# A change to a kernel

A Trainium2 kernel in Tile. Each change is traced through the code before it is run; then its result is given, and at the end why.

## The inputs

From the reference program:

~~~python
D_MODEL = 1024
BATCH = 1
SEQ = 256
DEPTH = 2
HGRN_HEADS = 8
HGRN_EXPAND = 128
HGRN_VDIM = 128
HGRN_KEY_WIDTH = HGRN_HEADS * HGRN_EXPAND
HGRN_VAL_WIDTH = HGRN_HEADS * HGRN_VDIM
HGRN_SCALE = HGRN_EXPAND ** -0.5
CHUNK = 64
F_MIN = 1e-6
CONV_CH = D_MODEL
CONV_K = 3
D_FF = 2816
N_EXPERTS = 8
TOP_K = 2
EPS = 1e-6
N_DENSE = (DEPTH + 1) // 2
N_MOE = DEPTH // 2
IN_SPLITS = (HGRN_KEY_WIDTH, HGRN_KEY_WIDTH, HGRN_VAL_WIDTH, HGRN_VAL_WIDTH,
             CONV_CH, CONV_CH, CONV_CH, D_MODEL, D_MODEL)
IN_WIDTH = sum(IN_SPLITS)
kernel_name = "hgrn2_shortconv_gated_merge_moe"
_drawn_inputs = setup_inputs
def setup_inputs(seed: int = 0) -> dict:
    key = jax.random.key(seed)
    ks = jax.random.split(key, 20)
    nrm = lambda k, shape, fan_in: jax.random.normal(k, shape, jnp.float32) * (fan_in ** -0.5)
    gain = lambda k, shape: 1.0 + 0.05 * jax.random.normal(k, shape, jnp.float32)
    return {
        "x": jax.random.normal(ks[0], (BATCH, SEQ, D_MODEL), jnp.float32),
        "w_in": nrm(ks[1], (DEPTH, D_MODEL, IN_WIDTH), D_MODEL),
        "lower_bounds": 0.1 * jax.random.normal(ks[2], (DEPTH, HGRN_KEY_WIDTH), jnp.float32),
        "hgrn_norm_w": gain(ks[3], (DEPTH, HGRN_VDIM)),
        "conv_w": nrm(ks[4], (DEPTH, CONV_K, CONV_CH), CONV_K),
        "w_proj_hgrn": nrm(ks[5], (DEPTH, HGRN_VAL_WIDTH, D_MODEL), HGRN_VAL_WIDTH),
        "w_proj_conv": nrm(ks[6], (DEPTH, CONV_CH, D_MODEL), CONV_CH),
        "w_out": nrm(ks[7], (DEPTH, D_MODEL, D_MODEL), D_MODEL),
        "norm_mix": gain(ks[8], (DEPTH, D_MODEL)),
        "norm_ffn": gain(ks[9], (DEPTH, D_MODEL)),
        "dense_w1": nrm(ks[10], (N_DENSE, D_MODEL, D_FF), D_MODEL),
        "dense_w3": nrm(ks[11], (N_DENSE, D_MODEL, D_FF), D_MODEL),
        "dense_w2": nrm(ks[12], (N_DENSE, D_FF, D_MODEL), D_FF),
        "router_w": nrm(ks[13], (N_MOE, D_MODEL, N_EXPERTS), D_MODEL),
        "expert_w1": nrm(ks[14], (N_MOE, N_EXPERTS, D_MODEL, D_FF), D_MODEL),
        "expert_w3": nrm(ks[15], (N_MOE, N_EXPERTS, D_MODEL, D_FF), D_MODEL),
        "expert_w2": nrm(ks[16], (N_MOE, N_EXPERTS, D_FF, D_MODEL), D_FF),
        "final_norm": gain(ks[17], (D_MODEL,)),
    }
def setup_inputs(seed=0):
    import zlib
    import numpy as np
    out = dict(_drawn_inputs(seed))
    spreads = {}
    factors = {'lower_bounds': 4.987}
    for name, (base, spread) in spreads.items():
        noise = np.random.default_rng([zlib.crc32(name.encode()), seed]).standard_normal(out[name].shape)
        drawn = base * np.exp(spread * noise) if base else spread * noise
        out[name] = __import__('jax').numpy.asarray(drawn.astype(out[name].dtype))
    for name, factor in factors.items():
        out[name] = (out[name] * factor).astype(out[name].dtype)
    return out
~~~

## The kernel

This version passes the check below.

~~~python
from contextlib import ExitStack, nullcontext
import concourse.bass as bass
import concourse.tile as tile
from concourse import mybir
from concourse._compat import with_exitstack
from concourse.masks import make_identity
F32 = mybir.dt.float32
F32R = mybir.dt.float32r
I32 = mybir.dt.int32
AF = mybir.ActivationFunctionType
ALU = mybir.AluOpType
AX = mybir.AxisListType
D = 1024
KT = D // 128
S = 256
TT = S // 128
H = 8
NL = 2
FF = 2816
NE = 8
EPS = 1e-6
F_MIN = 1e-6
QSCALE = 128 ** -0.5
FCH = [(c, min(512, FF - c)) for c in range(0, FF, 512)]
@with_exitstack
def trunk_kernel(ctx: ExitStack, tc: tile.TileContext, x, w_in, lower_bounds, hgrn_norm_w, conv_w,
                 w_proj_hgrn, w_proj_conv, w_out, norm_mix, norm_ffn, dense_w1, dense_w3,
                 dense_w2, router_w, expert_w1, expert_w3, expert_w2, final_norm, out):
    nc = tc.nc
    PS = bass.MemoryType.PSUM
    consts = ctx.enter_context(tc.tile_pool(name="consts", bufs=1))
    raws = ctx.enter_context(tc.tile_pool(name="raws", bufs=4))
    his = ctx.enter_context(tc.tile_pool(name="his", bufs=3))
    los = ctx.enter_context(tc.tile_pool(name="los", bufs=2))
    big = ctx.enter_context(tc.tile_pool(name="big", bufs=1))
    small = ctx.enter_context(tc.tile_pool(name="small", bufs=2))
    psum = ctx.enter_context(tc.tile_pool(name="psum", bufs=2, space=PS))
    def bc_row(ap1d, n):
        return bass.AP(tensor=ap1d.tensor, offset=ap1d.offset, ap=[[0, 128], [1, n]])
    def split(src, hi, lo):
        nc.scalar.activation(hi, src, AF.Copy)
        nc.vector.tensor_tensor(lo, src, hi.bitcast(F32), op=ALU.subtract)
    ring = {"raw": [None], "lo": [None], "once": [], "n": {"raw": 0, "lo": 0}, "fine": 0, "order": []}
    def from_ring(kind, pool, shape, dt):
        if kind == "raw" and ring["once"]:
            tag = ring["once"].pop(0)
        else:
            slots_ = ring[kind]
            tag = slots_[ring["n"][kind] % len(slots_)]
            ring["n"][kind] += 1
        if tag is None:
            return pool.tile(shape, dt, tag=kind, name="w" + kind)
        return big.tile(shape, dt, tag=tag, name="w" + kind)
    def wload(src2d, k0, nk, c0, ncol):
        ap = src2d[k0 * 128:(k0 + nk) * 128, c0:c0 + ncol].rearrange("(k p) c -> p k c", p=128)
        r = from_ring("raw", raws, [128, nk, ncol], F32)
        nc.sync.dma_start(r, ap)
        hi = his.tile([128, nk, ncol], F32R, tag="hi", name="whi")
        lo = from_ring("lo", los, [128, nk, ncol], F32R)
        order = ring["order"].pop(0) if ring["order"] else (None, None)
        step = 512 if ring["fine"] else nk * ncol
        ring["fine"] = max(ring["fine"] - 1, 0)
        rf, hf, lf = (a.rearrange("p k c -> p (k c)") for a in (r, hi, lo))
        for k in range(0, nk * ncol, step):
            ks = slice(k, k + step)
            with behind(order[0]):
                nc.scalar.activation(hf[:, ks], rf[:, ks], AF.Copy)
            with behind(order[1]):
                nc.vector.tensor_tensor(lf[:, ks], rf[:, ks], hf[:, ks].bitcast(F32), op=ALU.subtract)
        return hi, lo
    def behind(ins):
        return nullcontext() if ins is None else tc.issue_after(ins.ins)
    def ORDER(a, d):
        return [(None, None), (None, None), (None, d), (a, d)]
    beside = []
    def tick():
        while beside:
            try:
                next(beside[0])
                return
            except StopIteration:
                beside.pop(0)
    def flush(left=0):
        while len(beside) > left:
            tick()
    def mm_cols(src2d, c0, ncol, hh, hl):
        nct = ncol // 128
        ps = psum.tile([128, nct, S], F32, tag="mm", name="psb")
        nh = (KT * ncol + 2047) // 2048
        per = KT // nh
        for half in range(nh):
            wh, wl = wload(src2d, half * per, per, c0, ncol)
            for k in range(per):
                kt = half * per + k
                for ct in range(nct):
                    cs = slice(ct * 128, ct * 128 + 128)
                    first = kt == 0 and ct % 2 == 0
                    last = kt == KT - 1
                    o = ps[:, ct, :]
                    nc.tensor.matmul(o, wh[:, k, cs], hh[:, kt, :], start=first, stop=False,
                                     skip_group_check=True)
                    nc.tensor.matmul(o, wh[:, k, cs], hl[:, kt, :], start=False, stop=False,
                                     skip_group_check=True)
                    nc.tensor.matmul(o, wl[:, k, cs], hh[:, kt, :], start=False, stop=last,
                                     skip_group_check=True)
            tick()
        return ps
    def mm_toks(src2d, c0, hh, hl):
        ps = psum.tile([128, TT, 512], F32, tag="mm", name="psa")
        for half in range(2):
            wh, wl = wload(src2d, half * 4, 4, c0, 512)
            for k in range(4):
                kt = half * 4 + k
                for t in range(TT):
                    ts = slice(t * 128, t * 128 + 128)
                    o = ps[:, t, :]
                    nc.tensor.matmul(o, hh[:, kt, ts], wh[:, k, :], start=kt == 0, stop=False)
                    nc.tensor.matmul(o, hh[:, kt, ts], wl[:, k, :], start=False, stop=False)
                    nc.tensor.matmul(o, hl[:, kt, ts], wh[:, k, :], start=False, stop=kt == KT - 1)
            tick()
        return ps
    xt = consts.tile([128, TT, D], F32, name="xt")
    xsrc = x[0].rearrange("(t p) d -> p t d", p=128)
    prow = consts.tile([104, 128], F32, name="prow")
    nc.sync.dma_start(xt[:, 0, :], xsrc[:, 0, :])
    nc.sync.dma_start(xt[:, 1, :], xsrc[:, 1, :])
    LB, CONV, MIX, FFN_, FIN = 0, 16, 64, 80, 96
    nc.sync.dma_start(prow[LB:CONV, :], lower_bounds.rearrange("l (h k) -> (l h) k", k=128))
    nc.sync.dma_start(prow[CONV:MIX, :], conv_w.rearrange("l j (c p) -> (l j c) p", p=128))
    nc.sync.dma_start(prow[MIX:FFN_, :], norm_mix.rearrange("l (c p) -> (l c) p", p=128))
    nc.sync.dma_start(prow[FFN_:FIN, :], norm_ffn.rearrange("l (c p) -> (l c) p", p=128))
    nc.sync.dma_start(prow[FIN:104, :], final_norm.rearrange("(c p) -> c p", p=128))
    ident = consts.tile([128, 128], F32, name="ident")
    make_identity(nc, ident)
    mhalf = consts.tile([128, 2 * H], F32, name="mhalf")
    nc.vector.memset(mhalf, -0.5)
    msq = consts.tile([128, 2, TT], F32, name="msq")
    rstd = consts.tile([128, TT], F32, name="rstd")
    def square(t, dh, junk):
        cs = slice(dh * 512, dh * 512 + 512)
        nc.scalar.activation(junk[:, t, cs], xt[:, t, cs], AF.Square, scale=1.0 / 32,
                             accum_out=msq[:, dh, t:t + 1])
    def make_rstd():
        nc.vector.scalar_tensor_tensor(rstd, msq[:, 0, :], EPS, msq[:, 1, :], op0=ALU.add, op1=ALU.add)
        nc.gpsimd.tensor_tensor(rstd, rstd, mhalf[:, 0:TT], op=ALU.pow)
    def big8(tag, shape, dt=F32):
        return big.tile(shape, dt, tag=tag, name=tag)
    def normed(h):
        ring["fine"] = 4
        make_rstd()
        d = nc.vector.tensor_scalar(h[:, 0, :], xt[:, 0, :], rstd[:, 0:1], None, op0=ALU.mult)
        a = nc.scalar.activation(h[:, 1, :], xt[:, 1, :], AF.Copy, scale=rstd[:, 1:2])
        ring["order"] = ORDER(a, d)
    h0 = big8("tokA", [128, TT, D])
    for t in range(TT):
        for dh in range(2):
            square(t, dh, h0)
    normed(h0)
    pcp = psum.tile([128, 512], F32, tag="o", name="pcp")
    nc.tensor.transpose(pcp[:, 0:104], prow, ident[0:104, 0:104])
    pcol = consts.tile([128, 104], F32, name="pcol")
    nc.vector.tensor_copy(pcol, pcp[:, 0:104])
    def to_cols(src, tags, w=None):
        hh, hl = (big8(tag, [128, KT, S], F32R) for tag in tags)
        for j in range(KT // 2):
            ps = psum.tile([128, 2, S], F32, tag="so"[j % 2], name="pst")
            for i in range(2):
                kt = 2 * j + i
                for t in range(TT):
                    nc.tensor.transpose(ps[:, i, t * 128:t * 128 + 128],
                                        src[:, t, kt * 128:kt * 128 + 128], ident)
            if w is None:
                split(ps, hh[:, 2 * j:2 * j + 2, :], hl[:, 2 * j:2 * j + 2, :])
            else:
                for i in range(2):
                    kt = 2 * j + i
                    scaled_split(ps[:, i, :], pcol[:, w + kt:w + kt + 1], hh[:, kt, :], hl[:, kt, :])
        return hh, hl
    def scaled_split(src, wcol, hi, lo):
        nc.scalar.activation(hi, src, AF.Copy, scale=wcol)
        return nc.vector.scalar_tensor_tensor(lo, src, wcol, hi.bitcast(F32), op0=ALU.mult, op1=ALU.subtract)
    mix0 = to_cols(h0, ("hlA", "hlB"), MIX)
    lb = consts.tile([128, NL, H], F32, name="lb")
    om = consts.tile([128, NL, H], F32, name="om")
    l0, l1 = pcol[:, 0:8], pcol[:, 8:16]
    sm = consts.tile([128, 6, H], F32, name="sm")
    mx, e0, e1, sinv, s0, s1 = (sm[:, i, :] for i in range(6))
    nc.vector.tensor_tensor(mx, l0, l1, op=ALU.max)
    nc.vector.tensor_tensor(e0, l0, mx, op=ALU.subtract)
    nc.vector.tensor_tensor(e1, l1, mx, op=ALU.subtract)
    nc.scalar.activation(sm[:, 1:3, :], sm[:, 1:3, :], AF.Exp)
    nc.vector.tensor_tensor(sinv, e0, e1, op=ALU.add)
    nc.vector.reciprocal(sinv, sinv)
    nc.vector.tensor_tensor(s0, e0, sinv, op=ALU.mult)
    nc.vector.tensor_tensor(s1, e1, sinv, op=ALU.mult)
    nc.vector.tensor_tensor(lb[:, 0, :], s0, s0, op=ALU.subtract)
    nc.vector.tensor_tensor(lb[:, 1, :], s0, s1, op=ALU.add)
    nc.vector.tensor_tensor(lb[:, 1, :], lb[:, 1, :], s0, op=ALU.subtract)
    nc.vector.tensor_scalar(om, lb, -1.0, 1.0, op0=ALU.mult, op1=ALU.add)
    lt = consts.tile([128, NE, NE], F32, name="lt")
    nc.gpsimd.memset(lt, 1.0)
    nc.gpsimd.affine_select(out=lt, in_=lt, pattern=[[1, NE], [-1, NE]], compare_op=ALU.is_ge,
                            fill=0.0, base=-1, channel_multiplier=0)
    up = consts.tile([128, 128], F32, name="up")
    nc.gpsimd.memset(up, 1.0)
    nc.gpsimd.affine_select(out=up, in_=up, pattern=[[1, 128]], compare_op=ALU.is_ge, fill=0.0,
                            base=-1, channel_multiplier=-1)
    ones = consts.tile([128, 128], F32, name="ones")
    nc.gpsimd.memset(ones, 1.0)
    iota = consts.tile([128, 128], F32, name="iota")
    nc.gpsimd.iota(iota, pattern=[[1, 128]], base=0, channel_multiplier=0,
                   allow_small_or_imprecise_dtypes=True)
    bmask = consts.tile([128, 32, 4], F32, name="bmask")
    nc.gpsimd.memset(bmask, 1.0)
    nc.gpsimd.affine_select(out=bmask, in_=bmask, pattern=[[-4, 32], [0, 4]], compare_op=ALU.is_ge,
                            fill=0.0, base=0, channel_multiplier=1)
    nc.gpsimd.affine_select(out=bmask, in_=bmask, pattern=[[4, 32], [1, 4]], compare_op=ALU.is_ge,
                            fill=0.0, base=0, channel_multiplier=-1)
    levels = [4, 8, 16, 32, 64]
    masks = {}
    for m in levels[:3]:
        mk = consts.tile([128, 64 // m, m], F32, name=f"mask{m}")
        nc.gpsimd.memset(mk, 1.0)
        nc.gpsimd.affine_select(out=mk, in_=mk, pattern=[[-2 * m, 64 // m], [0, m]],
                                compare_op=ALU.is_ge, fill=0.0, base=0, channel_multiplier=1)
        nc.gpsimd.affine_select(out=mk, in_=mk, pattern=[[2 * m, 64 // m], [0, m]],
                                compare_op=ALU.is_ge, fill=0.0, base=m - 1, channel_multiplier=-1)
        masks[m] = mk
    def scores(fc, kk, qq, st):
        mul = lambda o, a, b: nc.vector.tensor_tensor(o, a, b, op=ALU.mult)
        rc = big8("bu", [128, 2, 1024])
        for g in range(2):
            fl, kf, qf = (a[g].rearrange("p h t -> p (h t)") for a in (fc, kk, qq))
            f4, k4, q4, r4 = (a.rearrange("p (b r) -> p b r", r=4) for a in (fl, kf, qf, rc[:, g]))
            mul(f4[:, :, 0], f4[:, :, 0], f4[:, :, 1])
            mul(f4[:, :, 3], f4[:, :, 3], f4[:, :, 2])
            yield
            nc.vector.reciprocal(r4[:, 0:128, 1:4], f4[:, 0:128, 1:4])
            yield
            nc.vector.reciprocal(r4[:, 128:256, 1:4], f4[:, 128:256, 1:4])
            yield
            mul(k4[:, :, 0], k4[:, :, 0], f4[:, :, 1])
            mul(k4[:, :, 2:4], k4[:, :, 2:4], r4[:, :, 2:4])
            mul(q4[:, :, 0], q4[:, :, 0], r4[:, :, 1])
            mul(q4[:, :, 2:4], q4[:, :, 2:4], f4[:, :, 2:4])
            yield
            for t in range(TT):
                ts = slice(t * 128, t * 128 + 128)
                ps = psum.tile([128, 4, 128], F32, tag="s", name="psd")
                for i in range(4):
                    nc.tensor.matmul(ps[:, i, :], kk[g][:, i, ts], qq[g][:, i, ts], start=i == 0, stop=True,
                                     skip_group_check=True)
                for i in range(4):
                    nc.vector.copy_predicated(st[g][t][:, i, :].rearrange("p (b r) -> p b r", r=4),
                                              bmask.bitcast(I32),
                                              ps[:, i, :].rearrange("p (b r) -> p b r", r=4))
            mul(k4, k4, f4[:, :, 3:4].to_broadcast([128, 256, 4]))
            mul(q4, q4, f4[:, :, 0:1].to_broadcast([128, 256, 4]))
            mul(f4[:, :, 0:1], f4[:, :, 0:1], f4[:, :, 3:4])
            yield
            for m in levels:
                nb = 64 // m
                for t in range(TT):
                    ps = psum.tile([128, 4, nb, m], F32, tag="s", name="psl")
                    qv = qq[g][:, :, t * 128:t * 128 + 128].rearrange("p h (b r) -> p h b r", r=2 * m)
                    sv = st[g][t].rearrange("p h (b r) -> p h b r", r=2 * m)
                    if m >= 32:
                        for b in range(nb):
                            rows = slice(2 * m * b, 2 * m * b + m)
                            for i in range(4):
                                nc.tensor.matmul(ps[rows, i, b, :], kk[g][:, i, t * 128 + 2 * m * b:t * 128 + 2 * m * b + m],
                                                 qv[:, i, b, m:2 * m], start=i == 0, stop=True,
                                                 skip_group_check=True)
                            nc.scalar.activation(sv[rows, :, b, m:2 * m], ps[rows, :, b, :], AF.Copy)
                        continue
                    for i in range(4):
                        nc.tensor.matmul(ps[:, i], kk[g][:, i, t * 128:t * 128 + 128],
                                         qv[:, i, :, m:2 * m], start=i == 0, stop=True,
                                         skip_group_check=True)
                    for i in range(4):
                        nc.vector.copy_predicated(sv[:, i, :, m:2 * m], masks[m].bitcast(I32), ps[:, i])
                n2 = 1024 // (2 * m)
                tv, kv, qv = (a.rearrange("p (b r) -> p b r", r=2 * m) for a in (fl, kf, qf))
                ta, tb = tv[:, :, 0:1], tv[:, :, m:m + 1]
                mul(kv[:, :, 0:m], kv[:, :, 0:m], tb.to_broadcast([128, n2, m]))
                mul(qv[:, :, m:2 * m], qv[:, :, m:2 * m], ta.to_broadcast([128, n2, m]))
                if m < 64:
                    mul(ta, ta, tb)
                yield
            ps = psum.tile([128, 4, 128], F32, tag="s", name="psx")
            for i in range(4):
                nc.tensor.matmul(ps[:, i, :], kk[g][:, i, 0:128], qq[g][:, i, 128:256], start=i == 0, stop=True,
                                 skip_group_check=True)
            nc.scalar.activation(st[g][2], ps, AF.Copy)
            yield
    def readout(st, v, gw, on):
        oss = small.tile([128, TT * H], F32, tag="oss", name="oss")
        orr = small.tile([128, TT * H], F32, tag="orr", name="orr")
        for t in range(TT):
            for g in range(2):
                ps = psum.tile([128, 4, 128], F32, tag="o", name="pso")
                for i in range(4):
                    hs = slice((g * 4 + i) * 128, (g * 4 + i) * 128 + 128)
                    if t == 0:
                        nc.tensor.matmul(ps[:, i, :], st[g][0][:, i, :], v[:, 0, hs], start=i == 0,
                                         stop=True, skip_group_check=True)
                    else:
                        nc.tensor.matmul(ps[:, i, :], st[g][2][:, i, :], v[:, 0, hs], start=i == 0,
                                         stop=False, skip_group_check=True)
                        nc.tensor.matmul(ps[:, i, :], st[g][1][:, i, :], v[:, 1, hs], start=False,
                                         stop=True, skip_group_check=True)
                c0 = t * H + g * 4
                for i in range(4):
                    hs = slice((g * 4 + i) * 128, (g * 4 + i) * 128 + 128)
                    nc.scalar.activation(on[:, t, hs], ps[:, i, :], AF.Square,
                                         accum_out=oss[:, c0 + i:c0 + i + 1])
                r = orr[:, c0:c0 + 4]
                nc.vector.tensor_scalar(r, oss[:, c0:c0 + 4], 1.0 / 128, EPS, op0=ALU.mult, op1=ALU.add)
                nc.gpsimd.tensor_tensor(r, r, mhalf[:, 0:4], op=ALU.pow)
                yield
                for i in range(4):
                    hs = slice((g * 4 + i) * 128, (g * 4 + i) * 128 + 128)
                    nc.vector.scalar_tensor_tensor(on[:, t, hs], ps[:, i, :], orr[:, c0 + i:c0 + i + 1],
                                                   gw[:, t, hs], op0=ALU.mult, op1=ALU.mult)
    moe_ps, last = {}, {}
    def route(l, half):
        if half == 0:
            rw = consts.tile([128, KT, NE], F32, name="rw")
            nc.gpsimd.dma_start(rw, router_w[l // 2].rearrange("(k p) e -> p k e", p=128))
            w = FFN_ + 8 * l
            nc.vector.tensor_tensor(rw, rw, pcol[:, w:w + KT, None].to_broadcast([128, KT, NE]), op=ALU.mult)
            moe_ps["rw"] = rw
            moe_ps["hc"] = big8("tokB", [128, KT, S])
            moe_ps["pl"] = psum.tile([128, TT, NE], F32, tag="o", name="pl")
        rw, hc, pl = moe_ps["rw"], moe_ps["hc"], moe_ps["pl"]
        for jj in range(half * 2, half * 2 + 2):
            ps = psum.tile([128, 2, S], F32, tag="s", name="pst")
            for i in range(2):
                kt = 2 * jj + i
                for t in range(TT):
                    nc.tensor.transpose(ps[:, i, t * 128:t * 128 + 128],
                                        xt[:, t, kt * 128:kt * 128 + 128], ident)
            if jj % 2 == 0:
                nc.scalar.activation(hc[:, 2 * jj:2 * jj + 2, :], ps, AF.Copy)
            else:
                nc.vector.tensor_copy(hc[:, 2 * jj:2 * jj + 2, :], ps)
        yield
        for kt in range(half * 4, half * 4 + 4):
            for t in range(TT):
                nc.tensor.matmul(pl[:, t, :], hc[:, kt, t * 128:t * 128 + 128], rw[:, kt, :],
                                 start=kt == 0 and t == 0, stop=kt == KT - 1, skip_group_check=True)
    def mixer(l):
        wi = w_in[l]
        if l == 0:
            hh, hl = mix0
        else:
            h = big8("tokA", [128, TT, D])
            normed(h)
            hh, hl = to_cols(h, ("hlA", "hlB"), MIX + 8 * l)
        col = lambda s, c: s * D + c * 512
        fall = big8("fc", [128, 2, 4, S])
        kall = big8("kk", [128, 2, 4, S])
        qall = big8("qq", [128, 2, 4, S])
        fc, kk, qq = ([a[:, g] for g in range(2)] for a in (fall, kall, qall))
        for g in range(2):
            ps = mm_cols(wi, col(1, g), 512, hh, hl)
            f, k = fc[g], kk[g]
            nc.scalar.activation(f, ps, AF.Sigmoid)
            nc.scalar.activation(k, ps, AF.Sigmoid, scale=-1.0)
            for i in range(4):
                hd = g * 4 + i
                nc.vector.tensor_scalar(f[:, i, :], f[:, i, :], om[:, l, hd:hd + 1], lb[:, l, hd:hd + 1],
                                        op0=ALU.mult, op1=ALU.add)
                nc.vector.tensor_scalar(k[:, i, :], k[:, i, :], om[:, l, hd:hd + 1], None, op0=ALU.mult)
            nc.vector.tensor_scalar(f, f, F_MIN, None, op0=ALU.max)
        for g in range(2):
            ps = mm_cols(wi, col(0, g), 512, hh, hl)
            nc.scalar.activation(qq[g], ps, AF.Silu)
            nc.vector.tensor_scalar(qq[g], qq[g], QSCALE, None, op0=ALU.mult)
        st = [[big.tile([128, 4, 128], F32, tag=f"st{g}{p}", name="st") for p in range(3)]
              for g in range(2)]
        for g in range(2):
            for p in range(2):
                nc.gpsimd.memset(st[g][p], 0.0)
        beside.append(scores(fc, kk, qq, st))
        v = big8("v", [128, TT, D])
        for g in range(2):
            ps = mm_toks(wi, col(2, g), hh, hl)
            nc.scalar.activation(v[:, :, g * 512:g * 512 + 512], ps, AF.Copy)
        gw = big8("tokB", [128, TT, D])
        hw = small.tile([128, 128], F32, tag="hw", name="hw", bufs=1)
        nc.gpsimd.dma_start(hw, bc_row(hgrn_norm_w[l], 128))
        for g in range(2):
            ps = mm_toks(wi, col(3, g), hh, hl)
            nc.scalar.activation(gw[:, :, g * 512:g * 512 + 512], ps, AF.Silu)
        gw3 = gw.rearrange("p t (h e) -> p (t h) e", e=128)
        nc.vector.tensor_tensor(gw3, gw3, hw[:, None, :].to_broadcast([128, TT * H, 128]), op=ALU.mult)
        sg = {}
        for s in (7, 8):
            sg[s] = big8(f"sg{s}", [128, KT, S])
            for g in range(2):
                ps = mm_cols(wi, col(s, g), 512, hh, hl)
                nc.scalar.activation(sg[s][:, g * 4:g * 4 + 4, :], ps, AF.Sigmoid)
        on = big8("tokA", [128, TT, D])
        beside.append(readout(st, v, gw, on))
        bu = big8("bu", [128, KT, S])
        for g in range(2):
            ps = mm_cols(wi, col(4, g), 512, hh, hl)
            nc.scalar.activation(bu[:, g * 4:g * 4 + 4, :], ps, AF.Copy)
        for g in range(2):
            ps = mm_cols(wi, col(6, g), 512, hh, hl)
            gs = slice(g * 4, g * 4 + 4)
            nc.vector.tensor_tensor(bu[:, gs, :], bu[:, gs, :], ps, op=ALU.mult)
        flush(1)
        cv = big8("fc", [128, KT, S])
        for ct in range(KT):
            wc = lambda j: pcol[:, CONV + (l * 3 + j) * 8 + ct:CONV + 1 + (l * 3 + j) * 8 + ct]
            nc.vector.tensor_scalar(cv[:, ct, :], bu[:, ct, :], wc(2), None, op0=ALU.mult)
            nc.vector.scalar_tensor_tensor(cv[:, ct, 1:S], bu[:, ct, 0:S - 1], wc(1), cv[:, ct, 1:S],
                                           op0=ALU.mult, op1=ALU.add)
            nc.vector.scalar_tensor_tensor(cv[:, ct, 2:S], bu[:, ct, 0:S - 2], wc(0), cv[:, ct, 2:S],
                                           op0=ALU.mult, op1=ALU.add)
        ych, ycl = (big8(tag, [128, KT, S], F32R) for tag in ("hlC", "hlD"))
        for g in range(2):
            ps = mm_cols(wi, col(5, g), 512, hh, hl)
            gs = slice(g * 4, g * 4 + 4)
            nc.vector.tensor_tensor(cv[:, gs, :], cv[:, gs, :], ps, op=ALU.mult)
            split(cv[:, gs, :], ych[:, gs, :], ycl[:, gs, :])
        for g in range(2):
            ps = mm_cols(w_proj_conv[l], g * 512, 512, ych, ycl)
            gs = slice(g * 4, g * 4 + 4)
            nc.vector.tensor_tensor(sg[8][:, gs, :], sg[8][:, gs, :], ps, op=ALU.mult)
            if g == 0:
                flush()
                oh, ol = to_cols(on, ("hlA", "hlB"))
        mh, ml = (big8(tag, [128, KT, S], F32R) for tag in ("hlC", "hlD"))
        for g in range(2):
            ps = mm_cols(w_proj_hgrn[l], g * 512, 512, oh, ol)
            for i in range(2):
                gs = slice(g * 4 + i * 2, g * 4 + i * 2 + 2)
                nc.vector.tensor_tensor(sg[7][:, gs, :], sg[7][:, gs, :], ps[:, i * 2:i * 2 + 2, :], op=ALU.mult)
                nc.vector.tensor_tensor(sg[7][:, gs, :], sg[7][:, gs, :], sg[8][:, gs, :], op=ALU.add)
                split(sg[7][:, gs, :], mh[:, gs, :], ml[:, gs, :])
        junk = big8("tokA", [128, TT, D])
        for g in range(2):
            ps = mm_toks(w_out[l], g * 512, mh, ml)
            cs = slice(g * 512, g * 512 + 512)
            for t in range(TT):
                nc.vector.tensor_tensor(xt[:, t, cs], xt[:, t, cs], ps[:, t, :], op=ALU.add)
                square(t, g, junk)
            if l % 2 == 1:
                beside.append(route(l, g))
        flush()
    def dense(l):
        h = big8("tokA", [128, TT, D])
        normed(h)
        hh, hl = to_cols(h, ("hlA", "hlB"), FFN_ + 8 * l)
        j = l // 2
        ys = [psum.tile([128, 512], F32, tag="o" if i < 2 else "s", name="y") for i in range(4)]
        pend = None
        def down(c0, n, ah, al):
            nt = n // 128
            parts = [(0, 512, 4), (512, 512, 4)] if n == 512 else [(0, 1024, nt)]
            for d0, dn, _ in parts:
                wh, wl = wload(dense_w2[j], c0 // 128, nt, d0, dn)
                for k in range(nt):
                    for t in range(TT):
                        ts = slice(t * 128, t * 128 + 128)
                        for dh in range(dn // 512):
                            o = ys[t * 2 + d0 // 512 + dh]
                            ds_ = slice(dh * 512, dh * 512 + 512)
                            first = c0 == 0 and k == 0
                            last = c0 + n == FF and k == nt - 1
                            nc.tensor.matmul(o, ah[:, k, ts], wh[:, k, ds_], start=first, stop=False)
                            nc.tensor.matmul(o, ah[:, k, ts], wl[:, k, ds_], start=False, stop=False)
                            nc.tensor.matmul(o, al[:, k, ts], wh[:, k, ds_], start=False, stop=last)
        for ci, (c0, n) in enumerate(FCH):
            nt = n // 128
            pa = mm_cols(dense_w1[j], c0, n, hh, hl)
            sa = big8(("fc", "kk")[ci % 2], [128, nt, S])
            nc.scalar.activation(sa, pa, AF.Silu)
            pb = mm_cols(dense_w3[j], c0, n, hh, hl)
            nc.vector.tensor_tensor(sa, sa, pb, op=ALU.mult)
            ah = big8(("qq", "v")[ci % 2], [128, nt, S], F32R)
            al = big8(("bu", "sg7")[ci % 2], [128, nt, S], F32R)
            split(sa, ah, al)
            if pend is not None:
                down(*pend)
            pend = (c0, n, ah, al)
        down(*pend)
        junk = big8("tokA", [128, TT, D])
        for t in range(TT):
            for dh in range(2):
                cs = slice(dh * 512, dh * 512 + 512)
                nc.vector.tensor_tensor(xt[:, t, cs], xt[:, t, cs], ys[t * 2 + dh], op=ALU.add)
                square(t, dh, junk)
    def moe(l):
        j = l // 2
        ring["fine"] = 4
        make_rstd()
        ring["once"] = ["fc", "qq", "v", "sg8"] + [None] * 4 + ["hlC", "hlD", "tokA"]
        ring["raw"] = ["sg8"] + [None] * 4 + ["hlC", "hlD"]
        ring["lo"] = [None] * 2 + ["tokB"]
        ring["n"] = {"raw": 0, "lo": 0}
        lg = consts.tile([128, TT, NE], F32, name="lg")
        nc.vector.tensor_tensor(lg, moe_ps["pl"], rstd[:, :, None].to_broadcast([128, TT, NE]), op=ALU.mult)
        rank = consts.tile([128, TT, NE], F32, name="rank")
        gt = consts.tile([128, TT, NE, NE], F32, name="gt")
        eq = consts.tile([128, TT, NE, NE], F32, name="eq")
        a = lg[:, :, None, :].to_broadcast([128, TT, NE, NE])
        b = lg[:, :, :, None].to_broadcast([128, TT, NE, NE])
        nc.vector.tensor_tensor(gt, a, b, op=ALU.is_gt)
        nc.vector.tensor_tensor(eq, a, b, op=ALU.is_equal)
        nc.vector.tensor_tensor(eq, eq, lt[:, None].to_broadcast([128, TT, NE, NE]), op=ALU.mult)
        nc.vector.tensor_tensor(gt, gt, eq, op=ALU.add)
        nc.vector.tensor_reduce(rank, gt, axis=AX.X, op=ALU.add)
        s1 = consts.tile([128, TT, NE], F32, name="sel1")
        s2 = consts.tile([128, TT, NE], F32, name="sel2")
        sel = consts.tile([128, TT, NE], F32, name="sel")
        d_sel = nc.vector.tensor_scalar(sel, rank, 2.0, None, op0=ALU.is_lt)
        pp = psum.tile([128, 3, NE], F32, tag="o", name="pp")
        nc.tensor.matmul(pp[:, 0, :], up, sel[:, 0, :], start=True, stop=True, skip_group_check=True)
        nc.tensor.matmul(pp[:, 1, :], ones, sel[:, 0, :], start=False, stop=False, skip_group_check=True)
        nc.tensor.matmul(pp[:, 1, :], up, sel[:, 1, :], start=False, stop=True, skip_group_check=True)
        nc.tensor.matmul(pp[:, 2, :], ones, sel[:, 0, :], start=False, stop=False, skip_group_check=True)
        nc.tensor.matmul(pp[:, 2, :], ones, sel[:, 1, :], start=False, stop=True, skip_group_check=True)
        posm = consts.tile([128, TT, NE], F32, name="posm")
        nc.vector.scalar_tensor_tensor(posm, pp[:, 0:2, :], 1.0, sel, op0=ALU.add, op1=ALU.mult)
        nc.vector.tensor_scalar(posm, posm, -1.0, None, op0=ALU.add)
        hh, hl = (big8(tag, [128, TT, D], F32R) for tag in ("hlA", "hlB"))
        for t in range(TT):
            a_hn = nc.scalar.activation(hh[:, t, :], xt[:, t, :], AF.Copy, scale=rstd[:, t:t + 1])
            with behind(d_sel):
                nc.vector.scalar_tensor_tensor(hl[:, t, :], xt[:, t, :], rstd[:, t:t + 1],
                                               hh[:, t, :].bitcast(F32), op0=ALU.mult, op1=ALU.subtract)
        cnt = consts.tile([128, 1], F32, name="cnt")
        cnti = consts.tile([128, 1], I32, name="cnti")
        tmp = consts.tile([128, TT, NE], F32, name="rtmp")
        top = consts.tile([128, 2, TT], F32, name="top")
        mx2 = consts.tile([128, TT], F32, name="mx2")
        gates = consts.tile([128, TT, NE], F32, name="gates")
        def make_gates():
            for i, s in enumerate((s1, s2)):
                nc.vector.tensor_tensor(tmp, lg, s, op=ALU.mult)
                nc.vector.tensor_reduce(top[:, i, :], tmp, axis=AX.X, op=ALU.add)
            nc.vector.tensor_tensor(mx2, top[:, 0, :], top[:, 1, :], op=ALU.max)
            for i in range(2):
                nc.vector.tensor_tensor(top[:, i, :], top[:, i, :], mx2, op=ALU.subtract)
            nc.scalar.activation(top, top, AF.Exp)
            nc.vector.tensor_tensor(mx2, top[:, 0, :], top[:, 1, :], op=ALU.add)
            nc.vector.reciprocal(mx2, mx2)
            for i in range(2):
                nc.vector.tensor_tensor(top[:, i, :], top[:, i, :], mx2, op=ALU.mult)
            for t in range(TT):
                nc.vector.tensor_scalar(gates[:, t, :], s1[:, t, :], top[:, 0, t:t + 1], None, op0=ALU.mult)
                nc.vector.scalar_tensor_tensor(gates[:, t, :], s2[:, t, :], top[:, 1, t:t + 1], gates[:, t, :],
                                               op0=ALU.mult, op1=ALU.add)
        def late():
            nc.vector.tensor_scalar(s1, rank, 0.0, None, op0=ALU.is_equal)
            nc.vector.tensor_scalar(s2, rank, 1.0, None, op0=ALU.is_equal)
            make_gates()
            nc.vector.tensor_reduce(cnt, pp[:, 2, :], axis=AX.X, op=ALU.max)
            nc.vector.tensor_copy(cnti, cnt)
        def slots(base):
            P2 = big8("sg7", [128, TT, NE, 128], F32R)
            P = [P2[:, t] for t in range(TT)]
            def hot(e2):
                for t in range(TT):
                    for e in (2 * e2, 2 * e2 + 1):
                        d = nc.vector.tensor_scalar(P[t][:, e, :], iota, float(base), posm[:, t, e:e + 1],
                                                    op0=ALU.add, op1=ALU.is_equal)
                return d
            def hot_t():
                PT = big8("v", [128, NE, S], F32R)
                for e2 in range(NE // 2):
                    ps = psum.tile([128, 2, S], F32, tag="s", name="ppt")
                    for i in range(2):
                        for t in range(TT):
                            nc.tensor.transpose(ps[:, i, t * 128:t * 128 + 128],
                                                P[t][:, 2 * e2 + i, :].bitcast(F32), ident)
                    nc.scalar.activation(PT[:, 2 * e2:2 * e2 + 2, :], ps, AF.Copy)
                return PT
            def gather(e2):
                xh = big8(("bu", "fc")[e2 % 2], [128, KT, 256], F32R)
                xl = big8(("kk", "qq")[e2 % 2], [128, KT, 256], F32R)
                for jj in range(KT // 2):
                    ps = psum.tile([128, 2, 256], F32, tag="so"[jj % 2] if e2 == 0 else "s", name="pg")
                    for i in range(2):
                        dsl = slice((2 * jj + i) * 128, (2 * jj + i) * 128 + 128)
                        n = 0
                        for t in range(TT):
                            for part in (hh, hl):
                                nc.tensor.matmul(ps[:, i, :], part[:, t, dsl], P[t][:, 2 * e2:2 * e2 + 2, :],
                                                 start=n == 0 and i == 0, stop=n == 3, skip_group_check=True)
                                n += 1
                    for i in range(2):
                        kt = 2 * jj + i
                        w = FFN_ + 8 * l + kt
                        last["gather"] = scaled_split(ps[:, i, :], pcol[:, w:w + 1], xh[:, kt, :], xl[:, kt, :])
                return xh, xl
            def up_proj(src, c0, n, o, xh, xl, es):
                nh = (KT * n + 2047) // 2048
                per = KT // nh
                for half in range(nh):
                    wh, wl = wload(src, half * per, per, c0, n)
                    for k in range(per):
                        kt = half * per + k
                        nc.tensor.matmul(o, xh[:, kt, es], wh[:, k, :], start=kt == 0, stop=False)
                        nc.tensor.matmul(o, xh[:, kt, es], wl[:, k, :], start=False, stop=False)
                        nc.tensor.matmul(o, xl[:, kt, es], wh[:, k, :], start=False, stop=kt == KT - 1)
            def turn(e, c0, n, ci, sa, ys):
                nt = n // 128
                ps = psum.tile([128, nt, 128], F32, tag="s", name="pta")
                for k in range(nt):
                    nc.tensor.transpose(ps[:, k, :], sa[:, k * 128:k * 128 + 128], ident)
                ah = big.tile([128, nt, 128], F32R, tag=f"st{ci % 2}1", name="ahe")
                al = big.tile([128, nt, 128], F32R, tag=f"st{ci % 2}2", name="ale")
                split(ps, ah, al)
                return e, c0, n, ah, al, ys
            def down(e, c0, n, ah, al, ys, PT):
                nt = n // 128
                if e == NE - 1 and c0 + n == FF:
                    ring["fine"] = 3
                for d0, dn in ([(0, 512), (512, 512)] if n == 512 else [(0, 1024)]):
                    wh, wl = wload(expert_w2[j, e], c0 // 128, nt, d0, dn)
                    for dh in range(dn // 512):
                        for k in range(nt):
                            o = ys[d0 // 512 + dh]
                            ds_ = slice(dh * 512, dh * 512 + 512)
                            first = c0 == 0 and k == 0
                            end = c0 + n == FF and k == nt - 1
                            nc.tensor.matmul(o, ah[:, k, :], wh[:, k, ds_], start=first, stop=False)
                            nc.tensor.matmul(o, ah[:, k, :], wl[:, k, ds_], start=False, stop=False)
                            nc.tensor.matmul(o, al[:, k, :], wh[:, k, ds_], start=False, stop=end)
                if c0 + n == FF:
                    if e == NE - 1:
                        junk = big8("kk", [128, TT, D])
                    yhl = big8("tokA", [128, 2, D], F32R)
                    yh, yl = yhl[:, 0], yhl[:, 1]
                    for dh in range(2):
                        cs = slice(dh * 512, dh * 512 + 512)
                        split(ys[dh], yh[:, cs], yl[:, cs])
                        for t in range(TT):
                            ps = psum.tile([128, 512], F32, tag="s", name="psc")
                            pt = PT[:, e, t * 128:t * 128 + 128]
                            nc.tensor.matmul(ps, pt, yh[:, cs], start=True, stop=False)
                            nc.tensor.matmul(ps, pt, yl[:, cs], start=False, stop=True)
                            nc.vector.scalar_tensor_tensor(xt[:, t, cs], ps, gates[:, t, e:e + 1],
                                                           xt[:, t, cs], op0=ALU.mult, op1=ALU.add)
                            if e == NE - 1:
                                square(t, dh, junk)
            pend = None
            PT = None
            d_hot = hot(0)
            if base == 0:
                ring["order"] = ORDER(a_hn, d_hot)
            nxt = gather(0)
            d_gather = last["gather"]
            for e in range(NE):
                if e % 2 == 0:
                    xh, xl = nxt
                es = slice((e % 2) * 128, (e % 2) * 128 + 128)
                ys = [psum.tile([128, 512], F32, tag="o", name="ye") for _ in range(2)]
                for ci, (c0, n) in enumerate(FCH):
                    ab = psum.tile([128, 2, 512], F32, tag="mm", name="ab")
                    up_proj(expert_w1[j, e], c0, n, ab[:, 0, 0:n], xh, xl, es)
                    if e == 0 and ci == 0:
                        with behind(d_gather):
                            for e2 in range(1, NE // 2):
                                hot(e2)
                            if base == 0:
                                late()
                    if e == 0 and ci == 3:
                        PT = hot_t()
                    if pend is not None:
                        pend = turn(*pend)
                    up_proj(expert_w3[j, e], c0, n, ab[:, 1, 0:n], xh, xl, es)
                    if e % 2 == 1 and e + 1 < NE and ci == 2:
                        nxt = gather(e // 2 + 1)
                    if pend is not None:
                        down(*pend, PT)
                    sa = big.tile([128, n], F32, tag=f"st{ci % 2}0", name="sae")
                    nc.scalar.activation(sa, ab[:, 0, 0:n], AF.Silu)
                    nc.vector.tensor_tensor(sa, sa, ab[:, 1, 0:n], op=ALU.mult)
                    pend = (e, c0, n, ci, sa, ys)
            down(*turn(*pend), PT)
        slots(0)
        n_max = nc.values_load(cnti[0:1, 0:1], min_val=0, max_val=S)
        with tc.If(n_max > 128):
            slots(128)
    for l in range(NL):
        mixer(l)
        if l % 2 == 0:
            dense(l)
        else:
            moe(l)
    fin = big8("tokA", [128, TT, D])
    wb = psum.tile([128, KT, 128], F32, tag="mm", name="wb")
    for c in range(KT):
        nc.tensor.matmul(wb[:, c, :], ident[0:104, FIN + c:FIN + c + 1].to_broadcast([104, 128]), prow,
                         start=c % 4 == 0, stop=True, skip_group_check=True)
    wb = wb.rearrange("p c k -> p (c k)")
    make_rstd()
    osrc = out[0].rearrange("(t p) d -> p t d", p=128)
    for t in range(TT):
        for dh in range(2):
            cs = slice(dh * 512, dh * 512 + 512)
            nc.vector.tensor_tensor(fin[:, t, cs], xt[:, t, cs], wb[:, cs], op=ALU.mult)
    for dh in range(2):
        cs = slice(dh * 512, dh * 512 + 512)
        nc.vector.tensor_scalar(fin[:, 0, cs], fin[:, 0, cs], rstd[:, 0:1], None, op0=ALU.mult)
        nc.scalar.activation(fin[:, 1, cs], fin[:, 1, cs], AF.Copy, scale=rstd[:, 1:2])
        for t in range(TT):
            nc.sync.dma_start(osrc[:, t, cs], fin[:, t, cs])
_INS = ['x', 'w_in', 'lower_bounds', 'hgrn_norm_w', 'conv_w', 'w_proj_hgrn', 'w_proj_conv', 'w_out',
        'norm_mix', 'norm_ffn', 'dense_w1', 'dense_w3', 'dense_w2', 'router_w', 'expert_w1',
        'expert_w3', 'expert_w2', 'final_norm']
_OUTS = [((1, 256, 1024), 'float32')]
def kernel(**inputs):
    import numpy as _np
    import concourse.bacc as _bacc
    import concourse.tile as _tile
    from concourse import mybir as _mybir
    from concourse.bass_utils import run_bass_kernel_spmd as _run
    nc = _bacc.Bacc("TRN2", target_bir_lowering=False, num_devices=1)
    arrays, args = {}, []
    for name in _INS:
        a = _np.ascontiguousarray(inputs[name])
        arrays[f"in_{name}_dram"] = a
        args.append(nc.dram_tensor(f"in_{name}_dram", a.shape, _mybir.dt.from_np(a.dtype), kind="ExternalInput").ap())
    for i, (shape, dtype) in enumerate(_OUTS):
        dt = _mybir.dt.from_np(_np.dtype(dtype))
        args.append(nc.dram_tensor(f"out_{i}_dram", shape, dt, kind="ExternalOutput").ap())
    with _tile.TileContext(nc) as tc:
        trunk_kernel(tc, *args)
    r = _run(nc, [arrays], core_ids=[0])
    got = tuple(r.results[0][f"out_{i}_dram"] for i in range(len(_OUTS)))
    return got[0]
~~~

## The check

Each version is built for the chip and then run in the instruction-level simulator with its race detector on. The run must end, and the outputs must be finite and agree with the reference within bounds. A version can fail by a data race, a semaphore race, a deadlock, NaN or inf, wrong values, a read of memory that it has not written, or a refusal by the build. The simulator fills memory that was never written with NaN and refuses most reads of bytes that still belong to an earlier tile. Tile gives a tile its slot at its first write; tiles of one tag take their slots in the order in which the code first writes them, while other ready work may be reordered; a deadlock over slots is found when the kernel is built.

## Change 1, to the kernel above

~~~diff
--- before.py
+++ after.py
@@ -331,8 +331,12 @@
             nc.vector.tensor_tensor(rw, rw, pcol[:, w:w + KT, None].to_broadcast([128, KT, NE]), op=ALU.mult)
             moe_ps["rw"] = rw
             moe_ps["hc"] = big8("tokB", [128, KT, S])
+            wb = big8("bu", [128, D])
+            nc.gpsimd.dma_start(wb, bc_row(norm_ffn[l], D))
+            moe_ps["wb"] = wb
+            moe_ps["xw"] = big8("kk", [128, TT, D])
             moe_ps["pl"] = psum.tile([128, TT, NE], F32, tag="o", name="pl")
-        rw, hc, pl = moe_ps["rw"], moe_ps["hc"], moe_ps["pl"]
+        rw, hc, pl, wb, xw = (moe_ps[n] for n in ("rw", "hc", "pl", "wb", "xw"))
         for jj in range(half * 2, half * 2 + 2):
             ps = psum.tile([128, 2, S], F32, tag="s", name="pst")
             for i in range(2):
@@ -344,6 +348,9 @@
                 nc.scalar.activation(hc[:, 2 * jj:2 * jj + 2, :], ps, AF.Copy)
             else:
                 nc.vector.tensor_copy(hc[:, 2 * jj:2 * jj + 2, :], ps)
+        cs = slice(half * 512, half * 512 + 512)
+        for t in range(TT):
+            nc.vector.tensor_tensor(xw[:, t, cs], xt[:, t, cs], wb[:, cs], op=ALU.mult)
         yield
         for kt in range(half * 4, half * 4 + 4):
             for t in range(TT):
@@ -498,7 +505,7 @@
         j = l // 2
         ring["fine"] = 4
         make_rstd()
-        ring["once"] = ["fc", "qq", "v", "sg8"] + [None] * 4 + ["hlC", "hlD", "tokA"]
+        ring["once"] = (["fc", "qq", "v", "sg8"] + [None] * 4 + ["hlC", "hlD", "tokA"]) * 2
         ring["raw"] = ["sg8"] + [None] * 4 + ["hlC", "hlD"]
         ring["lo"] = [None] * 2 + ["tokB"]
         ring["n"] = {"raw": 0, "lo": 0}
@@ -529,9 +536,10 @@
         nc.vector.tensor_scalar(posm, posm, -1.0, None, op0=ALU.add)
         hh, hl = (big8(tag, [128, TT, D], F32R) for tag in ("hlA", "hlB"))
         for t in range(TT):
-            a_hn = nc.scalar.activation(hh[:, t, :], xt[:, t, :], AF.Copy, scale=rstd[:, t:t + 1])
+            xw = moe_ps["xw"]
+            a_hn = nc.scalar.activation(hh[:, t, :], xw[:, t, :], AF.Copy, scale=rstd[:, t:t + 1])
             with behind(d_sel):
-                nc.vector.scalar_tensor_tensor(hl[:, t, :], xt[:, t, :], rstd[:, t:t + 1],
+                nc.vector.scalar_tensor_tensor(hl[:, t, :], xw[:, t, :], rstd[:, t:t + 1],
                                                hh[:, t, :].bitcast(F32), op0=ALU.mult, op1=ALU.subtract)
         cnt = consts.tile([128, 1], F32, name="cnt")
         cnti = consts.tile([128, 1], I32, name="cnti")
@@ -584,19 +592,19 @@
                 xh = big8(("bu", "fc")[e2 % 2], [128, KT, 256], F32R)
                 xl = big8(("kk", "qq")[e2 % 2], [128, KT, 256], F32R)
                 for jj in range(KT // 2):
-                    ps = psum.tile([128, 2, 256], F32, tag="so"[jj % 2] if e2 == 0 else "s", name="pg")
-                    for i in range(2):
-                        dsl = slice((2 * jj + i) * 128, (2 * jj + i) * 128 + 128)
-                        n = 0
-                        for t in range(TT):
-                            for part in (hh, hl):
+                    for part, x_ in ((hh, xh), (hl, xl)):
+                        tag = "so"[part is hl] if e2 == 0 else "s"
+                        ps = psum.tile([128, 2, 256], F32, tag=tag, name="pg")
+                        for i in range(2):
+                            dsl = slice((2 * jj + i) * 128, (2 * jj + i) * 128 + 128)
+                            for t in range(TT):
                                 nc.tensor.matmul(ps[:, i, :], part[:, t, dsl], P[t][:, 2 * e2:2 * e2 + 2, :],
-                                                 start=n == 0 and i == 0, stop=n == 3, skip_group_check=True)
-                                n += 1
-                    for i in range(2):
-                        kt = 2 * jj + i
-                        w = FFN_ + 8 * l + kt
-                        last["gather"] = scaled_split(ps[:, i, :], pcol[:, w:w + 1], xh[:, kt, :], xl[:, kt, :])
+                                                 start=t == 0 and i == 0, stop=t == 1, skip_group_check=True)
+                        dst = x_[:, 2 * jj:2 * jj + 2, :]
+                        if part is hh:
+                            nc.scalar.activation(dst, ps, AF.Copy)
+                        else:
+                            last["gather"] = nc.vector.tensor_copy(dst, ps)
                 return xh, xl
             def up_proj(src, c0, n, o, xh, xl, es):
                 nh = (KT * n + 2047) // 2048
@@ -685,6 +693,11 @@
                     pend = (e, c0, n, ci, sa, ys)
             down(*turn(*pend), PT)
         slots(0)
+        wb = psum.tile([128, KT, 128], F32, tag="mm", name="wb")
+        for c in range(KT):
+            nc.tensor.matmul(wb[:, c, :], ident[0:104, FIN + c:FIN + c + 1].to_broadcast([104, 128]), prow,
+                             start=c % 4 == 0, stop=True, skip_group_check=True)
+        last["wb"] = wb.rearrange("p c k -> p (c k)")
         n_max = nc.values_load(cnti[0:1, 0:1], min_val=0, max_val=S)
         with tc.If(n_max > 128):
             slots(128)
@@ -695,11 +708,7 @@
         else:
             moe(l)
     fin = big8("tokA", [128, TT, D])
-    wb = psum.tile([128, KT, 128], F32, tag="mm", name="wb")
-    for c in range(KT):
-        nc.tensor.matmul(wb[:, c, :], ident[0:104, FIN + c:FIN + c + 1].to_broadcast([104, 128]), prow,
-                         start=c % 4 == 0, stop=True, skip_group_check=True)
-    wb = wb.rearrange("p c k -> p (c k)")
+    wb = last["wb"]
     make_rstd()
     osrc = out[0].rearrange("(t p) d -> p t d", p=128)
     for t in range(TT):
~~~

### Trace

1. The hunks in order.
- `route`: new `wb` (tag "bu", [128,1024], 4 KiB) filled by a gpsimd DMA, and new `xw` (tag "kk", 8 KiB). Each half adds two VectorE multiplies.
- `ring["once"]`: 11 entries become 22.
- `moe` head: `hh`/`hl` (hlA/hlB) now come from `xw` instead of `xt`.
- `gather`: one PSUM tile per part. For e2 == 0, hh uses tag "s" and hl tag "o"; otherwise both use "s". Plain copies go into `xh`/`xl`.
- After `slots(0)`: PSUM `wb` (tag "mm", 2 banks) is written before `tc.If`.
- Tail: the old `wb` block goes and `last["wb"]` is read.

2. Route writes and reads. `wb` is created under `half == 0`, is filled whole by `bc_row(norm_ffn[l], D)`, and is put in `moe_ps`. The AP `[[0,128],[1,1024]]` repeats its source, not its destination, which is legal for a DMA. Half 0 multiplies columns 0:512 and half 1 columns 512:1024, for t = 0 and 1, so all 2048 columns of `xw` are written. Does `xt` already hold the residual sum? `beside.append(route(l, g))` follows both `xt[:, t, cs]` adds for g, and the generator body runs later still, so the read is of the new data. `flush()` at the end of `mixer` completes half 1 before `moe`.

3. Tag owners at that point. "bu": `rc` of scores, the conv `bu`, then the weight `wb`. The conv `bu` is last read in the `cv` loop, well before `w_out`. "kk": `kall` is last read by scores, which is finished before `cv`. Next owners: `gather(0)` first writes `xh` in "bu" and `xl` in "kk". Could `xl` wait on `xw` in a circle? The readers of `xw` are the four `hh`/`hl` instructions, which need only `rstd` and `xw`; the gather matmuls already need their results. The wait points backwards only.

4. New operands. `xw` multiply: two SBUF inputs, both starting at partition 0, fp32, so there is no quadrant mismatch. `tensor_copy(dst, ps)` has one PSUM input and a 4-byte SBUF output of float32r. ACT Copy likewise. GpSimd touches no PSUM here. Nothing illegal is seen.

5. Values. Before: (hh+hl) gathered, then scaled by the norm weight and split. Now hh = rounded(x·w·rstd) and hl = x·w·rstd − hh, each gathered by a one-hot P. A one-hot sum leaves each value unchanged, and the copy to float32r rounds a value already rounded. `pcol[FFN_+8l+kt]` at partition p is norm_ffn[l][kt·128+p], and `wb` column kt·128+p is the same number, so the weight is applied exactly once. The router uses `hc` from raw `xt` with `rw` carrying the weight, unchanged. Only fp32 rounding order moves.

6. Gather flags. ps is [128,2,256] fp32, 2 KiB, one bank. Trip i=0,t=0: start clears the bank's written bits and overwrites. i=0,t=1: adds. i=1,t=0: start False over columns 256:512, bits clear, so it overwrites. i=1,t=1: adds. The Trainium skill's PSUM page gives this behaviour for groups sharing a bank on disjoint columns. The second `part` has its own tile and its own start. `"so"[part is hl]` gives "s" for hh and "o" for hl.

7. Tag "o" under `gather(0)`: now four tiles instead of two, while `pp` is still live, since `cnt` reads `pp[:, 2, :]` in `late()`, placed behind `d_gather`. Can the second "o" tile need `pp`'s slot? Slots: `pp` holds one and the gather tiles take the other after `pl` is read. In the earlier kernel jj=1 and jj=3 already put two "o" tiles behind a live `pp` whose release followed the jj=3 vector operation. Strict alternation would have closed a cycle there, and that kernel builds. So slots come from whatever is free, and four tiles cycle through the one slot, each freed by its own `tensor_copy`. `ys` first writes "o" in `down` at ci=1, after `late()`. `last["gather"]` is the final hl copy (jj=3), on VectorE like `late()`, and it waits on nothing from `late()`.

8. The doubled ring, e=0. ci=0 uses loads 1–4: fc, qq, v, sg8. ci=1: 5–8 None, down 9–10 hlC, hlD. ci=2: w1 11 tokA, 12 fc; w3 13 qq, 14 v; down 15 sg8, 16 None. ci=3: w1 17–18 None; then `PT` in "v"; w3 19 None, 20 hlC; down 21 hlD, 22 tokA. Then the `raw` ring takes over. Does any load meet a live tenant? `PT` is first written after load 14, whose only readers are its ACT copy and its subtract; those wait on hi/lo slots freed by earlier matmuls, not on PT. "fc" and "qq" get their gather tenants at e=1, ci=2, far after loads 12 and 13. "tokA" gets `yhl` when expert 0's last chunk is finished, after load 22. hlC and hlD hold only raw weights by now. sg8 at 15 precedes the raw ring's sg8. All raw tiles are at most 8 KiB. No forward wait appears.

9. `order` and `fine` still pop once per wload. `ORDER(a_hn, d_hot)` binds loads 3 and 4 to instructions issued earlier in code, so no loop forms.

10. PSUM `wb` across the If. Space: mm 2×2 banks, s 2, o 2, eight in all, unchanged. `wb` takes one mm slot until the `fin` multiplies after the If. Inside `slots(128)`, `ab` must run on the other slot. Is one enough? An `ab` is written by up_proj w1 and w3 and read by Silu and the multiply. Between its first write and that last read stand `hot`, `hot_t`, `turn`, `gather`, `down` (PSUM tags s, o), never the next `ab`. So `ab` n+1 waits for the multiply of `ab` n, which needs nothing later. By step 7 the free slot is the one given, not `wb`'s. Slower, no cycle.

11. `wb` contents. Start at c=0 and c=4, one per bank; `prow` and `ident` are consts never rewritten. `last` at this scope is the dict; the boolean `last` names are local to `mm_cols` and `dense`. `moe(1)` runs before the tail, so the key exists. The matmuls lie outside the If, so `wb` is written whether or not the branch runs, and no tile in the branch can own its banks while it is live. If the branch is skipped the tail reads the same data.

12. Weighing. The riskiest access is the tail read of `wb` held over a branch whose `ab` tiles share its tag. It closes through `ab`'s last reader `nc.vector.tensor_tensor(sa, sa, ab[:, 1, 0:n], op=ALU.mult)`, which frees the remaining slot every chunk. The next riskiest is load 14 in "v" before `PT`, closed by the code order of first writes. No fault was found; the forecast is a pass, with slot handling around the If as the leftover doubt.

Verdict before the run: it passes the check (chance of passing: 86 in 100).

### Result

The version deadlocked.

~~~text
DeadlockException: Deadlock detected!
Tile ab_13782 (needed by I-13724, BassTileConditionalBlock from kernel.py::702) is waiting for a slot of tag 'mm' of pool 'psum' (bufs=2); only 1 of that tag's slots is held (by wb_13701), but this control-flow block can't start until as many are free as its body uses.
If the tiles on a line above must be live at the same time, raise bufs= for their tag or give some of them another tag.
  line 743, in kernel: with _tile.TileContext(nc) as tc:
~~~

## Trying a fix

The message says that `ab_13782`, a tile of the conditional block, wants a slot of PSUM tag 'mm', which has 2. `wb_13701` holds one, so 1 is held, and the block cannot start until as many are free as its body uses. The body uses both, because `slots(128)` writes a new `ab` for every chunk. The change moved the `wb` matmuls before `tc.If` but left its reader, the `fin` multiply, after it. The multiply follows the block and the block waits for `wb`'s release: a circle. Step 10 asked only whether one slot could carry the body, not what its entry demands. The line at fault is `last["wb"] = wb.rearrange("p c k -> p (c k)")`. A repair must free the bank pair before the branch; copying the row to SBUF does so and keeps the early matmuls.

~~~diff
--- before.py
+++ after.py
@@ -698,5 +698,7 @@
             nc.tensor.matmul(wb[:, c, :], ident[0:104, FIN + c:FIN + c + 1].to_broadcast([104, 128]), prow,
                              start=c % 4 == 0, stop=True, skip_group_check=True)
-        last["wb"] = wb.rearrange("p c k -> p (c k)")
+        wrow = small.tile([128, D], F32, tag="hw", name="wrow", bufs=1)
+        nc.scalar.activation(wrow, wb.rearrange("p c k -> p (c k)"), AF.Copy)
+        last["wb"] = wrow
         n_max = nc.values_load(cnti[0:1, 0:1], min_val=0, max_val=S)
         with tc.If(n_max > 128):
~~~

The copy becomes the last reader of PSUM `wb`, so both 'mm' slots can be free at the block. `wrow` shares tag "hw", whose earlier tenant is last read in `mixer` and which `slots` never touches. That tag grows from 512 to 4096 bytes per partition; by a count of the pools, about 203.5 KiB becomes 207, against roughly 208 usable. Space is the main risk. The multiply then reads two fp32 SBUF inputs, both from partition 0, with unchanged values. Chance of passing: 83 in 100.

The patched version passed the check.

The run confirms that the deadlock is gone and that the wider "hw" tag fits; the patched version was not run on a chip. The patch cures the fault: PSUM `wb` is released before the block, and the matmuls stay ahead of it. What it gives up is 3584 bytes per partition and the direct PSUM read in the tail, and it adds one ScalarE copy. The sentence that a repair must free the bank pair before the branch is too strict: writing `wb` after the If, as the kernel before change 1 does, also leaves both slots to the block, but gives up the early matmuls. The hunks of the change passed together, so none is proven alone.

## Why change 1 failed

The message states the rule that decides the case: a control-flow block starts only when as many slots of a tag are free as its body uses. A tile of such a tag that the body does not itself use and that is read after the block can therefore never be held across it when the body uses every slot. In the kernel before change 1 the same PSUM tile was first written after the If, and that position protected it.

On a chip. The build stops while the instructions are being ordered, so no program exists and nothing reaches a chip.

The trace in hindsight. Step 10 went wrong. It found the right place, a `wb` held over the If, and asked "Is one enough?". It answered by walking `ab` tile by tile: "So `ab` n+1 waits for the multiply of `ab` n". That assumed the body is scheduled instruction by instruction and can live on whatever slot is left. The whole block is one unit that needs its slots free before it starts, so the walk could not settle the question.

The printed code gave the count: `bufs=2` on `psum`, 48 `ab` tiles of tag "mm" in `slots(128)` (8 experts times 6 chunks), and a reader behind the block, through `wb = last["wb"]`.

Step 11's remark that "no tile in the branch can own its banks while it is live" is the conflict itself, read as a protection. Step 12 then ranked this access riskiest and closed it with the multiply that frees `ab`, which does not free `wb`. In the patched version the row that crosses the If lies in SBUF under "hw", a tag that the body does not allocate. Step 3's "need only `rstd` and `xw`" is also incomplete: the `hl` instructions read `hh` and are issued behind `d_sel`. Both come earlier in the code, so the conclusion of that step stands. The load numbers of step 8 recount correctly.

To carry over. When a change makes a pool tile live across a `tc.If`, compare its tag with the tags that the body allocates, and count free slots for the body as a whole before the block starts. A tile-by-tile argument inside the body does not close that question.
